# A change to a kernel

A Trainium2 kernel in raw Bass. Each change is traced through the code before it is run; then its result is given, and at the end why.

## The inputs

From the reference program:

~~~python
D_MODEL = 1024
BATCH = 1
SEQ = 256
DEPTH = 2
HEAD_DIM = 64
D_RNN = D_MODEL // 2
H_RNN = D_RNN // HEAD_DIM
RNN_BLOCK = D_RNN // H_RNN
CONV_W = 4
RG_C = 8.0
H_FOX = (D_MODEL // 2) // HEAD_DIM
FOX_W = H_FOX * HEAD_DIM
H_SB = D_MODEL // HEAD_DIM
SB_W = H_SB * HEAD_DIM
D_FF = 11 * D_MODEL // 4
Q_BLOCK = 128
RMS_EPS = 1e-6
N_EVEN = (DEPTH + 1) // 2
N_ODD = DEPTH // 2
HY_IN = 2 * D_RNN + 3 * FOX_W + H_FOX
HY_MIX = D_RNN + FOX_W
GRID_W = 64
CTX_LEN = 256
A_HEADS = 8
A_KV_HEADS = 2
A_WINDOW = 128
A_BLOCK = 128
B_HEADS = 8
NA_ROWS = 8
NA_COLS = 16
QA_W = A_HEADS * HEAD_DIM
KVA_W = A_KV_HEADS * HEAD_DIM
QKVB_W = B_HEADS * HEAD_DIM
EVEN_SPLITS = (QA_W, QA_W + KVA_W, QA_W + 2 * KVA_W, QA_W + 2 * KVA_W + QKVB_W, QA_W + 2 * KVA_W + 2 * QKVB_W)
EVEN_IN = QA_W + 2 * KVA_W + 3 * QKVB_W
EVEN_OUT = (A_HEADS + B_HEADS) * HEAD_DIM
C_HEADS = 16
C_Q_RANK = 384
C_KV_RANK = 256
C_NOPE = 64
C_ROPE = 32
C_V = 64
C_IN = C_Q_RANK + C_KV_RANK + C_ROPE
def setup_inputs(seed=0):
    out = dict(first_inputs(seed))
    for name, value in second_inputs(seed + 1).items():
        if name != "x":
            out[name + "_2"] = value
    return out
def setup_inputs(seed=0):
    import zlib
    import numpy as np
    out = dict(_drawn_inputs(seed))
    spreads = {}
    factors = {'rg_conv_b': 2.921,
     'rg_gate_b': 8.0,
     'fox_qk_norm': 4.707,
     'norm_mix_2': 8.0,
     'a_q_norm_2': 8.0,
     'a_k_norm_2': 8.0,
     'a_sink_2': 8.0,
     'b_q_norm_2': 8.0,
     'b_k_norm_2': 8.0,
     'b_rpb_2': 8.0,
     'o_qa_norm_2': 8.0,
     'o_kva_norm_2': 7.807,
     'o_qn_nope_2': 8.0,
     'o_qn_rope_2': 8.0,
     'o_kn_nope_2': 8.0,
     'o_kn_rope_2': 8.0}
    for name, (base, spread) in spreads.items():
        noise = np.random.default_rng([zlib.crc32(name.encode()), seed]).standard_normal(out[name].shape)
        drawn = base * np.exp(spread * noise) if base else spread * noise
        out[name] = jnp.asarray(drawn.astype(out[name].dtype))
    for name, factor in factors.items():
        out[name] = (out[name] * factor).astype(out[name].dtype)
    return out
~~~

## The kernel

This version passes the check below. Parts that the changes do not touch are left out, as marked.

~~~python
from contextlib import ExitStack
import numpy as np
import concourse.bass as bass
from concourse import mybir
ALU = mybir.AluOpType
ACT = mybir.ActivationFunctionType
F32 = mybir.dt.float32
F32R = mybir.dt.float32r
AX_X = mybir.AxisListType.X
P = 128
D = 1024
DC = D // P
T = 256
# ... lines 14 to 24 left out
GRID = 64
NA_COLS = 16
_VECS = [("ffn_norm", 32), ("mix_norm", 16), ("conv_w", 16), ("conv_b", 4), ("gate_b", 8), ("lam", 4),
         ("fox_g", 2), ("fox_fb", 1), ("norm_mix", 16), ("norm_mlp", 16), ("a_qn", 1), ("a_kn", 1),
         ("b_qn", 1), ("b_kn", 1), ("qa_norm", 3), ("kva_norm", 2), ("qn", 2), ("kn", 2),
         ("ada_b", 96), ("cond", 16), ("sink", 8)]
VOFF, _n = {}, 0
for _name, _w in _VECS:
# ... lines 33 to 39 stand in the diff
def weight_plan():
    return [("ffn_in0", 22, SLOT), ("ffn_out0", 16, FH * P), ("hy_in", 10, SLOT), ("hy_out", 4, SLOT),
# ... lines 42 to 44 left out
            ("mlp_in0", 8, SLOT), ("mlp_out0", 8, SLOT), ("mlp_in1", 8, SLOT), ("mlp_out1", 8, SLOT),
            ("o_in", 3, SLOT), ("o_up", 5, SLOT), ("o_out", 4, SLOT),
            ("mlp_in2", 16, SLOT), ("mlp_out2", 16, SLOT)]
def build(nc, ap):
    with ExitStack() as ctx:
        def sb(name, shape, dt=F32):
            return ctx.enter_context(nc.sbuf_tensor(name, shape, dt))
        def sem(name):
            return ctx.enter_context(nc.semaphore(name))
        x = sb("x_res", [P, DC, TJ])
        h_both = sb("h_both", [P, 2, DC, TJ], F32R)
        hh, hl = h_both[:, 0, :, :], h_both[:, 1, :, :]
        raw = [sb(f"raw{i}", [P, SLOT]) for i in range(2)]
        wh = [sb(f"w_hi{i}", [P, SLOT], F32R) for i in range(2)]
        wl = [sb(f"w_lo{i}", [P, SLOT], F32R) for i in range(2)]
        scr = sb("scratch", [P, 4096])
        small = sb("small", [P, 64])
        vecs = sb("vecs", [P, NV])
        base_c = sb("base_c", [P, 2 * P + 2])
        mods = sb("mods", [P, 96, 2])
        gmod = sb("gmod", [P, 6, DC])
        cond_s = sb("cond_silu", [P, DC, 32])
        ada_part = sb("ada_part", [P, 64])
        n_blk = sb("norm_blk", [P, 6 * T])
        n_sq = n_blk[:, 0:TJ].rearrange("p (a b) -> p a b", a=2)
        n_acc, n_root, n_inv, n_add = (n_blk[:, k * T:(k + 1) * T] for k in range(2, 6))
        ffn_gl, ffn_ul = n_sq[:, 0, :], n_sq[:, 1, :]
        st_small = sb("step_small", [P, 64])
        e_tmp = sb("rope_tmp", [P, T])
# ... lines 74 to 79 stand in the diff
        gh, gl = g_both[:, 0, :], g_both[:, 1, :]
        arena = nc.alloc_sbuf_tensor_at("arena", [P, 16384], F32, offset=at)
        assert int(nc.sbuf_base) <= at - 4 * SLOT
        psum = ctx.enter_context(nc.psum_tensor("psum", [P, 8, 512], F32))
# ... lines 84 to 98 left out
        cs = Carve(scr)
        s_buf, p_buf, pt_buf = cs(2, 512), cs(3, 512), cs(2, 512)
        row_t = cs(512)
        cs2 = Carve(scr)
        sq_buf, tmp_buf = cs2(2, 512), cs2(4, 256)
        cs5 = Carve(scr)
# ... lines 105 to 110 stand in the diff
        f_qk, f_v, u_pad, gate_t = ch_(8, T), ch_(2, 512), ch_(4, 260), ch_(4, T)
        xc, ra, ia, th = ch_(4, T), ch_(4, T), ch_(4, T), ch_(4, T)
# ... lines 113 to 133 left out
        cst = Carve(scr)
        st_p, st_pt = cst(4, TJ), cst(4, TJ)
        h_sq = scr[:, 0:2 * TJ].rearrange("p (a b) -> p a b", a=2)
        e_sq = n_blk[:, 0:2 * TJ].rearrange("p (a b) -> p a b", a=2)
        e_row = n_blk[:, 2 * TJ:3 * TJ]
# ... lines 139 to 155 left out
        b_diag = scr[:, 2560:3072].rearrange("p (a b) -> p a b", a=4)
        b_t = scr[:, 3072:4096].rearrange("p (a b) -> p a b", a=4)
        NORMS = [dict(layer=0, which=0, name="norm_mix", cols=slice(T, TJ), slot=0, adds=7, r_bank=6,
                      items=[(c, 1) for c in range(DC)],
                      sq=[scr[:, 1792 + T * n:1792 + T * n + T] for n in range(2)], acc=scr[:, 2304:2304 + T]),
                 dict(layer=0, which=0, name="norm_mix", cols=slice(0, T), slot=0, adds=7, r_bank=6,
                      items=[(c, 0) for c in range(DC)], sq=[n_sq[:, n, :] for n in range(2)], acc=n_acc),
                 dict(layer=0, which=1, name="norm_mlp", cols=slice(0, TJ), slot=2, adds=7, r_bank=6,
                      items=[(c, w) for c in range(DC) for w in range(2)], sq=[e_sq[:, n, :] for n in range(2)], acc=e_row),
                 dict(layer=1, which=0, name="norm_mix", cols=slice(0, TJ), slot=4, adds=7, r_bank=3,
                      items=[(c, w) for w in range(2) for c in range(DC)], sq=[e_sq[:, n, :] for n in range(2)], acc=e_row),
                 dict(layer=1, which=1, name="norm_mlp", cols=slice(0, T), slot=0, adds=6, r_bank=6,
# ... lines 168 to 176 left out
        def vec(name, i=0, rows=P):
            return vecs[0:rows, VOFF[name] + i:VOFF[name] + i + 1]
# ... lines 179 to 194 left out
        ada_loaded = sem("ada_loaded")
        ada_done = sem("ada_done")
        gate_done, gate_low, gate_sum = sem("gate_done"), sem("gate_low"), sem("gate_sum")
        up_low, ffn_made = sem("up_low"), sem("ffn_made")
# ... lines 199 to 204 stand in the diff
        bank_free = sem("bank_free")
        tanh_done = sem("tanh_done")
# ... lines 207 to 230 left out
        b_diag_made, b_spread, b_t_made, b_hi_made = (sem("b_diag_made"), sem("b_spread"), sem("b_t_made"),
# ... lines 232 to 245 left out
        def wait(eng, s, v):
            if isinstance(v, int) and v <= 0:
                return
            eng.wait_ge(s, v)
        def loop(eng, n, body, peel):
            for i in range(int(peel)):
                body(i)
            if n > peel:
                with eng.Fori(int(peel), n) as i:
                    body(i)
        def pick(t, i, cols):
            if isinstance(i, int):
                return t[:, i, cols]
            return t[:, bass.ds(i, 1), cols].rearrange("p a b -> p (a b)")
        def flat(t, start, size):
            return t[:, start:start + size] if isinstance(start, int) else t[:, bass.ds(start, size)]
# ... lines 262 to 265 left out
            def n(self, name, by=0):
                self.k[name] = self.k.get(name, 0) + by
                return self.k[name]
# ... lines 269 to 359 left out
        def even_order():
            def unit(n):
# ... lines 362 to 413 left out
        V_SIDE = {0: 4, 1: 5, 2: 6, 3: 7}
# ... lines 415 to 480 left out
        def _(sp):
            sp.dma_start(vecs[:], ap["vecs"]).then_inc(vecs_loaded, 16)
            p, off = 0, 0
            for name, n, width in weight_plan():
                panels = ap["weights"][off:off + n * P * width].rearrange("(n p w) -> n p w", p=P, w=width)
                def load(j, s, base=p, panels=panels, width=width):
                    wait(sp, lo_ready, 2 * (base + j - 1))
                    src = panels[j] if isinstance(j, int) else panels[bass.ds(j, 1)].rearrange("n p w -> (n p) w")
# ... lines 489 to 511 left out
        def _(pool):
            def ada_load(k):
                wait(pool, ada_done, k)
                src = ap["ada"][k] if isinstance(k, int) else ap["ada"][bass.ds(k, 1)].rearrange("n p w -> (n p) w")
                pool.dma_start(raw_a[:], src).then_inc(ada_loaded, 16)
            def ada_loads(first, end):
                if first == 0:
                    ada_load(0)
                with pool.Fori(max(first, 1), end) as k:
                    ada_load(k)
            pool.wait_ge(lat_loaded[3], 16)
# ... lines 523 to 538 stand in the diff
            def hi(s, turn, e, w, between=None):
                act.wait_ge(raw_loaded[s], 16 * turn)
                wait(act, gemm_done, e)
# ... lines 542 to 545 left out
            def hi_next(rel, i, per_iter, e, w, between=None):
                base = pos.p + rel + 1
                if not isinstance(i, int) or base + per_iter * i <= LAST_PANEL:
# ... lines 549 to 571 left out
            def b_root(n):
                job = NORMS[n]
                act.wait_ge(b_summed, n + 1)
                nc.scalar.activation(small[:, 16:16 + job["tiles"]].unsqueeze(2),
                                     psum[:, job["bank"]:job["bank"] + job["tiles"], 0:1], ACT.Sqrt,
                                     bias=small[:, 40:41]).then_inc(b_rooted, 1)
            def b_hi(n, items):
                job = NORMS[n]
                for i in items:
                    (c, w), g = job["items"][i], job["n_item"] + i
                    col = 48 * job["layer"] + 24 * job["which"] + c
                    act.wait_ge(b_t_made, g + 1)
                    nc.scalar.activation(hh[:, c, who_cols(w)], b_t[:, g % 4, :], ACT.Identity,
                                         bias=mods[:, col, w:w + 1]).then_inc(b_hi_made, 1)
            def stage(n, per_iter, ev, units, extra=None, peel=0, last=False, w=SLOT, lead=None, then=None):
                def body(i, last_turn=False):
                    for j in range(per_iter):
                        at_end = last_turn and j == per_iter - 1
                        leads = lead if isinstance(i, int) and i == 0 and j == 0 else None
# ... lines 591 to 604 left out
            def swiglu(i, j):
# ... lines 606 to 615 left out
                nc.scalar.activation(ffn_t[:, j, :], ffn_a[:, j, :], ACT.Tanh, scale=0.5).then_inc(tanh_done, 1)
# ... lines 617 to 648 left out
            def tell(s, out, in_, func, **kw):
                nc.scalar.activation(out, in_, func, **kw).then_inc(s, 1)
# ... lines 651 to 741 left out
            def stick_pair(k):
                if k < 8:
                    for h in (2 * k, 2 * k + 1):
                        act.wait_ge(sb_z_in, h + 1)
                        nc.scalar.activation(sb_e[:, h % 2, :], sb_e[:, h % 2, :], ACT.Exp, scale=-1.0).then_inc(sb_e_done, 1)
# ... lines 747 to 754 left out
            def step_slot(k, first, end):
# ... lines 756 to 761 left out
                if k < end:
# ... lines 763 to 767 left out
                    for n, (m, t, col) in enumerate(s["jobs"]):
                        nc.scalar.activation(st_p[:, 2 * (k % 2) + m, col:col + s["L"]], psum[:, 2 + m, col:col + s["L"]],
                                             ACT.Exp, bias=st_small[:, z + n:z + n + 1],
                                             accum_out=st_small[:, 8 + z + n:9 + z + n]).then_inc(st_exp, 1)
# ... lines 772 to 818 left out
            def latent():
                unit_of = {}
                for what, k in latent_order():
# ... lines 822 to 867 left out
                    elif what == "out":
# ... lines 869 to 871 left out
                        if k == 4:
                            nc.scalar.preload_act_table_set("sqrt_and_others")
# ... lines 874 to 887 left out
            cond = vecs[:, VOFF["cond"]:VOFF["cond"] + 16]
            ask(ACT.Tanh, small[:, 24:40], cond, scale=0.5)
            for f in range(4):
# ... lines 891 to 894 left out
                elif f == 2:
                    for what, k in stick_order():
                        if what == "proj":
                            stage(1, 1, 1, 1, lead=(lambda: square_one(7)) if k == (0, 0) else None)
                            if k == (0, 0):
                                nc.scalar.preload_act_table_set("natural_log_exp_and_others")
# ... lines 901 to 907 left out
            def final_square(i, j):
                c = 2 * i + j
                if c:
# ... lines 911 to 916 stand in the diff
            act.wait_ge(bank_free, pos.u + 2)
            b_square(3, 7)
# ... lines 919 to 922 left out
        def _(dve):
# ... lines 924 to 930 left out
            def step(ins):
                after(do(ins))
# ... lines 933 to 956 left out
            def stage(n, per_iter, ev, units, evac, peel=0, last=False, w=SLOT, split=False):
                def body(i, last_turn=False):
                    for j in range(per_iter):
                        at_end = last_turn and j == per_iter - 1
                        already = split and isinstance(i, int) and i == 0 and j == 0
                        if not (at_end and last) and not already:
                            lo_next(j, i, per_iter, SLOT if at_end else w)
                        evac(i, j)
# ... lines 965 to 969 left out
                pos.p += n * per_iter
                pos.e += ev * n * per_iter
# ... lines 972 to 979 stand in the diff
                                    ALU.subtract).then_inc(g_ready, 1)
                def up(n, j, u):
                    dve.wait_ge(up_low, n + 1)
                    V.tensor_tensor(e_tmp[:], psum[:, UP + u % 2, 0:T] if isinstance(u, int) else
                                    psum[:, UP + (pos.u + j) % 2, 0:T], ffn_ul, ALU.add).then_inc(bank_free, 1)
                    freed(u)
                    dve.wait_ge(ffn_seq, n + 1)
                    V.tensor_tensor(ffn_g[:, j, :], ffn_u[:], e_tmp[:], ALU.mult).then_inc(ffn_made, 1)
                def evac(i, j):
                    peeled = isinstance(i, int) and i == 0
                    first = peeled and j == 0
                    u = pos.u + 2 * i + j
                    n, c = n0 + 2 * i + j, 2 * i + j
                    b = (pos.u + j) % 2
                    if first:
                        inverse_norm()
                    else:
                        up(n - 1, 1 - j, u - 1)
                    dve.wait_ge(gate_low, n + 1)
                    V.tensor_tensor(n_add, psum[:, FFN_FIRST if first else b, 0:T], ffn_gl, ALU.add).then_inc(gate_sum, 1)
                    dve.wait_ge(gate_sum, n + 1)
                    V.tensor_tensor(ffn_a[:, j, :], n_add, n_inv, ALU.mult).then_inc(scaled_a, 1)
                    if not first:
                        low(n - 1, 1 - j, c - 1)
                    dve.wait_ge(tanh_done, n + 1)
                    if not first:
# ... lines 1006 to 1015 stand in the diff
                return evac, last
            def ada_turn(k):
                dve.wait_ge(ada_done, k + 1)
                V.transpose(ada_part[:], psum[:, ADA_BANK, 0:64]).then_inc(ada_turned, 1)
            def ada_add(k):
                dve.wait_ge(ada_turned, k + 1)
                m = mods[:, 2 * k:2 * k + 2, :] if isinstance(k, int) else mods[:, bass.ds(2 * k, 2), :]
                c0 = VOFF["ada_b"] + 2 * k
# ... lines 1024 to 1029 stand in the diff
            def accumulate(c):
                dve.wait_ge(n_sq_made, pos.n("sqn") + c + 1)
                if c == 0:
                    ins = V.tensor_copy(n_acc, n_sq[:, 0, :])
                else:
                    ins = V.tensor_tensor(n_acc, n_acc, n_sq[:, c % 2, :], ALU.add)
# ... lines 1036 to 1048 left out
            def inverse_columns():
                dve.wait_ge(n_turned, pos.n("turned", 1))
                step(V.tensor_copy(small[:, 16:18].unsqueeze(2),
                                   psum[:, 7, T:T + 16].rearrange("p (a b) -> p a b", a=2)[:, :, 0:1]))
            def ffn_out(f, gain):
# ... lines 1054 to 1060 stand in the diff
                            b_add(0, c)
                    if f == 3 and q >= 7:
                        if q < 15:
# ... lines 1064 to 1071 stand in the diff
                        V.scalar_tensor_tensor(n_add, psum[:, (pos.u + c) % 2, 0:T], 0.25, n_inv, ALU.mult,
                                               ALU.mult).then_inc(bank_free, 1)
                        freed(pos.u + c)
                        V.tensor_tensor(x[:, c, 0:T], x[:, c, 0:T], n_add, ALU.add).then_inc(x_new, 1)
                        dve.wait_ge(x_new, pos.n("xn", 1))
                        if gain:
                            prepare(c, gain(c))
                            if c:
# ... lines 1080 to 1087 stand in the diff
                    accumulate(7)
                    prepared()
# ... lines 1090 to 1092 left out
            def pair_out(k, u, gain, ps=None):
# ... lines 1094 to 1096 left out
                V.tensor_tensor(xs, ps, xs, ALU.add).then_inc(bank_free, 1)
# ... lines 1098 to 1108 left out
            inv_rows = n_inv.unsqueeze(1).broadcast_to([P, 2, T])
            inv_cols = small[:, 16:18].unsqueeze(2).broadcast_to([P, 2, T])
# ... lines 1111 to 1120 left out
            def proj(units, by=None, before=None):
# ... lines 1122 to 1125 left out
                for unit in units:
                    evac_copies(unit(pos.u % 2), pos.e + 1, by)
# ... lines 1128 to 1140 left out
            cond = vecs[:, VOFF["cond"]:VOFF["cond"] + 16]
            dve.wait_ge(from_act, pos.n("ask", 1))
            step(V.scalar_tensor_tensor(small[:, 24:40], small[:, 24:40], 1.0, cond, ALU.add, ALU.mult))
# ... lines 1144 to 1150 stand in the diff
                pos.n("g", 22)
                pos.n("fseq", 22)
# ... lines 1153 to 1175 left out
            def hybrid():
                halves = lambda b: psum[:, b, :].rearrange("p (a b) -> p a b", a=2)
                lam = vecs[:, VOFF["lam"]:VOFF["lam"] + 4]
                u_, w_, q_, sp4 = small[:, 44:48], small[:, 48:52], small[:, 52:56], small[:, 56:60]
                cw = lambda j, c: vec("conv_w", 4 * j + c)
                step(V.tensor_scalar(small[:, 24:32], vecs[:, VOFF["gate_b"]:VOFF["gate_b"] + 8], 0.5, None, ALU.mult))
# ... lines 1182 to 1192 left out
                for what, k in hybrid_dve_order():
# ... lines 1194 to 1196 left out
                    if what in ("proj", "evac") or what == "half" and k[1] == 1:
# ... lines 1198 to 1207 left out
                    elif what == "lam" and k == 1:
                        dve.wait_ge(h_lam_in, 1)
                        step(V.tensor_scalar(w_, u_, 1.0, None, ALU.add))
                        step(V.tensor_scalar(sp4, w_, -1.0, 1e-30, ALU.add, ALU.max))
# ... lines 1212 to 1310 left out
            def stick_pair(k):
                if k < 8:
                    wait(dve, sb_w_done, 2 * k - 2)
                    for h in (2 * k, 2 * k + 1):
                        dve.wait_ge(sb_z_done, h + 1)
                        z = sb_z[:, h % 4, :]
                        step(V.scalar_tensor_tensor(z, psum[:, 2 + h % 2, 0:384], HD ** -0.5, s_mask[:],
                                                    ALU.mult, ALU.add))
                        V.scalar_tensor_tensor(sb_e[:, h % 2, :], z, -1.0, z, ALU.mult, ALU.max).then_inc(sb_z_in, 1)
                if 1 <= k <= 8:
                    for h in (2 * k - 2, 2 * k - 1):
                        dve.wait_ge(sb_i_done, h + 1)
                        V.tensor_tensor(sb_z[:, h % 4, :], psum[:, 4 + h % 2, 0:384], sb_z[:, h % 4, :],
                                        ALU.add).then_inc(sb_i_in, 1)
                if k < 8:
                    for h in (2 * k, 2 * k + 1):
                        dve.wait_ge(sb_e_done, 4 * k + 3 + h % 2)
                        V.scalar_tensor_tensor(sb_n[:, h % 2, :], sb_z[:, h % 4, :], 0.0, sb_e[:, h % 2, :], ALU.max,
                                               ALU.add).then_inc(sb_n_in, 1)
# ... lines 1330 to 1359 left out
            def mod(layer, what, c, who):
                return mods[:, 48 * layer + 8 * what + c, who:who + 1]
            def derive(layer, which, name, who, slot):
                c0 = 48 * layer + 8 * (1 + 3 * which)
                g = vecs[:, VOFF[name] + 8 * layer:VOFF[name] + 8 * layer + 8]
# ... lines 1365 to 1371 stand in the diff
                dve.wait_ge(b_sq_made, 8 * n + c + 1)
                if c == 0:
                    ins = V.tensor_copy(job["acc"], job["sq"][0])
                else:
                    ins = V.tensor_tensor(job["acc"], job["acc"], job["sq"][c % 2], ALU.add)
                ins.then_inc(b_acc_done, 1)
                dve.wait_ge(b_acc_done, job["n_acc"] + c + 1)
            def b_inverse(n):
# ... lines 1380 to 1383 left out
                for t in range(job["tiles"]):
                    V.tensor_scalar(b_diag[:, t, :], ident, r[:, t:t + 1], float(D), ALU.mult,
                                    ALU.mult).then_inc(b_diag_made, 1)
            def b_scale(n, i):
                job = NORMS[n]
                (c, w), g = job["items"][i], job["n_item"] + i
                dve.wait_ge(b_spread, n + 1)
# ... lines 1391 to 1395 left out
            def b_low(n, i):
# ... lines 1397 to 1399 left out
                V.scalar_tensor_tensor(hl[:, c, who_cols(w)], b_t[:, g % 4, :],
                                       mod(job["layer"], 3 * job["which"], c, w), hh[:, c, who_cols(w)].bitcast(F32),
                                       ALU.add, ALU.subtract).then_inc(hc_ready if w else hl_ready, 1)
# ... lines 1403 to 1411 left out
            def gated_unit(c, bank, e, u, layer, what, joint):
                dve.wait_ge(gemm_done, e)
                m = 48 * layer + 8 * what + c
                for who in range(2 if joint else 1):
                    cols = slice(T * who, T * who + T)
                    g = mods[:, m, who:who + 1] if isinstance(c, int) else \
                        mods[:, bass.ds(m, 1), who:who + 1].rearrange("p a b -> p (a b)")
                    xs = pick(x, c, cols)
                    ins = V.scalar_tensor_tensor(xs, psum[:, bank, cols], g, xs, ALU.mult, ALU.add)
                ins.then_inc(bank_free, 1)
                freed(u)
            def step_shift(k):
# ... lines 1424 to 1433 left out
                if s["kind"] == "a":
                    o = VOFF["sink"] + c
                    sink = vecs[:, o:o + 5:4].unsqueeze(2).broadcast_to(wide)
                    nsink = st_small[:, 48 + c:48 + c + 5:4].unsqueeze(2).broadcast_to(wide)
                    pair = lambda v: v.rearrange("p (a b) -> p a b", a=2)
                    step(V.scalar_tensor_tensor(pair(nm), pair(mx), -1.0, nsink, ALU.mult, ALU.min))
                    V.tensor_tensor(pair(sn), pair(nm), sink, ALU.add).then_inc(st_shifted, 1)
# ... lines 1441 to 1471 left out
            def even():
# ... lines 1473 to 1477 left out
                def bias_piece(n):
# ... lines 1479 to 1482 left out
                    V.tensor_tensor(heads, heads, col_mask.unsqueeze(1).broadcast_to([P, 2, T]),
                                    ALU.add).then_inc(e_bias_ready, 1)
# ... lines 1485 to 1496 left out
                for what, k in even_order():
# ... lines 1498 to 1521 left out
                    elif what == "rope":
# ... lines 1523 to 1526 left out
                        V.tensor_tensor(e_qk[:, k, 0:T], e_qk[:, k, 0:T], e_tmp[:], ALU.add).then_inc(e_roped, 1)
# ... lines 1528 to 1553 left out
                V.tensor_tensor(flat(gl, dst, 512), mlp_g[:], flat(gh, dst, 512).bitcast(F32),
                                ALU.subtract).then_inc(g_ready, 1)
                dve.wait_ge(g_ready, gn)
# ... lines 1557 to 1570 stand in the diff
                        b_add(3, k - 2)
                    gated_unit(k, (pos.u + j) % 2, pos.e + k + 1, pos.u + k, 0, 5, True)
                stage(4, 2, 1, 2, evac_out, peel=4 if final else 0)
                if final:
                    b_add(3, 6)
            def mlp_latent():
                fb, gb = pos.n("fseq"), pos.n("g")
                def evac(i, j):
                    k = 2 * i + j
                    relu2((pos.u + j) % 2, pos.e + k + 1, pos.u + k, k * 512, fb + 2 * k, gb + k + 1,
                          isinstance(i, int) and i == 0 and j == 0)
                stage(8, 2, 1, 2, evac, peel=1, split=True)
                pos.n("fseq", 32)
                pos.n("g", 16)
                def evac_out(i, j):
                    if j % 2:
# ... lines 1587 to 1590 left out
                        g = mods[:, m, 0:1] if isinstance(k, int) else \
                            mods[:, bass.ds(m, 1), 0:1].rearrange("p a b -> p (a b)")
                        xs = pick(x, k, slice(0, T))
                        wide_seq(V.scalar_tensor_tensor(xs, psum[:, bank, T:TJ], g, xs, ALU.mult, ALU.add), k)
                        V.scalar_tensor_tensor(xs, psum[:, bank, 0:T], g, xs, ALU.mult, ALU.add).then_inc(bank_free, 1)
                        freed(pos.u + k)
                stage(4, 4, 1, 2, evac_out, last=True)
            def latent():
                step(V.tensor_scalar(st_small[:, 58:60], vecs[:, VOFF["qn"]:VOFF["qn"] + 2], MQ ** -0.5, None, ALU.mult))
# ... lines 1600 to 1608 left out
                for what, k in latent_order():
# ... lines 1610 to 1648 left out
                    elif what == "rope":
# ... lines 1650 to 1658 left out
                        V.tensor_tensor(v, v, t, ALU.add).then_inc(e_roped, 1)
# ... lines 1660 to 1681 left out
            dve.wait_ge(ada_in, ADA_PANELS)
# ... lines 1683 to 1690 left out
        def _(pe):
# ... lines 1692 to 1721 left out
            def two_chunks(out, s, c0=0):
                for m in range(2):
                    ins = product(out[:, m * T:(m + 1) * T],
                                  [(*wtile(s, k, m, 2 * P), hh[:, k, c0:c0 + T], hl[:, k, c0:c0 + T])
# ... lines 1726 to 1760 left out
            def turn_inverse():
                pe.wait_ge(n_inv_done, pos.n("norms"))
                for t in range(2):
                    ins = nc.tensor.transpose(psum[:, 7, T + 8 * t:T + 8 * t + 8], n_inv[0:8, t * P:(t + 1) * P],
# ... lines 1765 to 1778 stand in the diff
                stage(11, 2, 1, 2, into, peel=1)
                gb = pos.n("g", 22) - 22
                pe.wait_ge(g_ready, gb + 11)
                def out_of(i, j, s):
# ... lines 1783 to 1786 left out
                    for k in range(FH):
                        a, g0 = k * P, (half * FH + k) * T
                        first, last = half == 0 and k == 0, half == 1 and k == FH - 1
                        if isinstance(i, int) and j == 1:
                            pe.wait_ge(g_ready, gb + FH + k + 1)
                        mm(out, wh[s][:, a:a + P], gh[:, g0:g0 + T], start=first, stop=False)
# ... lines 1793 to 1806 stand in the diff
                for c in range(DC):
                    for q in range(4):
                        r = 32 * q
                        own = raw_a[:, c * T:(c + 1) * T].rearrange("p (a b) -> p a b", a=2)[:, :, r:r + 32]
                        ins = mm(psum[r:r + 32, ADA_BANK, 0:64], cond_s[:, c, :], own, start=c == 0, stop=c == DC - 1,
                                 tile_position=(0, r))
                ins.then_inc(ada_done, 1)
# ... lines 1814 to 1824 left out
            def b_broadcast(n):
                job = NORMS[n]
                c0 = job["cols"].start
                if n > 1:
                    keep_clock(3, psum[:, 7, 0:T])
                for t in range(job["tiles"]):
                    pe.wait_ge(b_diag_made, job["n_diag"] + t + 1)
                    ins = mm(psum[:, job["r_bank"], c0 + t * P:c0 + (t + 1) * P], mean_w, b_diag[:, t, :], start=True,
                             stop=True)
                ins.then_inc(b_spread, 1)
# ... lines 1835 to 1841 left out
            def unit():
# ... lines 1843 to 1851 left out
            def chunk_unit(s, m, width, n, kc=DC, src=(hh, hl), k0=0, col=None):
                a0 = m * P if col is None else col
                out = unit()
# ... lines 1855 to 1857 left out
            def token_tiles(s, tiles, col, cols, width):
                out = unit()
# ... lines 1860 to 1904 left out
            def hybrid():
                spread_of = {}
                for what, k in hybrid_order():
                    if what == "proj" or what == "half" and k[1] == 0:
                        s = take()
                    if what == "proj":
                        if k in (6, 7):
                            token_tiles(s, (0, 1), 0, 2 * P, 2 * P)
                        else:
                            (two_chunks if k else first_chunks)(unit(), s).then_inc(gemm_done, 1)
# ... lines 1915 to 2021 left out
            def stick():
                u0 = pos.u
                for what, k in stick_order():
                    if what == "proj":
                        s = take()
                        if k[1] < 2:
                            (two_chunks if k != (0, 0) else first_chunks)(unit(), s).then_inc(gemm_done, 1)
# ... lines 2029 to 2256 left out
            def latent():
# ... lines 2258 to 2261 left out
                for what, k in latent_order():
# ... lines 2263 to 2304 left out
                    elif what == "v":
# ... lines 2306 to 2313 left out
                        out, made = (psum[:, V_SIDE[k], :], v_made) if k in V_SIDE else (unit(), gemm_done)
                        tile = slice(t * P, (t + 1) * P)
                        cols = [slice(kk * D + half * TJ, kk * D + half * TJ + TJ) for kk in range(2)]
                        product(out, [(kv_of(lat_hi, kk)[:, tile], kv_of(lat_lo, kk)[:, tile], wh[s][:, cols[kk]],
                                       wl[s][:, cols[kk]]) for kk in range(2)]).then_inc(made, 1)
# ... lines 2319 to 2415 left out
EV, _e = {}, 0
for _name, _n, _w in weight_plan():
    EV[_name] = _e
# ... lines 2419 to 2424 left out
def _panel(w, c0, c1):
    k = w.shape[0] // P
    out = w[:, c0:c1].reshape(k, P, c1 - c0).transpose(1, 0, 2).reshape(P, -1)
    pad = SLOT - out.shape[1]
    return np.pad(out, ((0, 0), (0, pad))) if pad > 0 else out
def _weights(i):
# ... lines 2431 to 2477 left out
    parts["mlp_out2"] = [_panel(w2[1][half * 2048:(half + 1) * 2048], P * c, P * (c + 1))
# ... lines 2479 to 2481 left out
    for name, n, w in weight_plan():
        assert len(parts[name]) == n, name
        for a in parts[name]:
            assert a.shape == (P, w), (name, a.shape)
            flat[at:at + P * w] = a.reshape(-1)
            at += P * w
    return flat
def _vectors(i):
    v = np.zeros((P, NV), np.float32)
    def put(name, a):
        v[:a.shape[0], VOFF[name]:VOFF[name] + a.shape[1]] = a
    two = lambda a: np.concatenate([a, a])[:, None]
    put("ffn_norm", _cols(i["ffn_norm"].reshape(-1), 32))
    put("mix_norm", _cols(i["mix_norm"].reshape(-1), 16))
    put("conv_w", _cols(i["rg_conv_w"][0].reshape(-1), 16))
    put("conv_b", _cols(i["rg_conv_b"][0], 4))
    put("gate_b", _cols(i["rg_gate_b"][0].reshape(-1), 8))
    put("lam", _cols(i["rg_lambda"][0], 4))
    put("fox_g", np.concatenate([two(i["fox_qk_norm"][0, 0]), two(i["fox_qk_norm"][0, 1])], axis=1))
    put("fox_fb", i["fox_fgate_b"][0][:, None])
    put("norm_mix", _cols(i["norm_mix_2"].reshape(-1), 16))
    put("norm_mlp", _cols(i["norm_mlp_2"].reshape(-1), 16))
# ... lines 2504 to 2507 left out
    for name, a in (("qn", "q"), ("kn", "k")):
        put(name, np.stack([np.tile(i[f"o_{a}n_nope_2"][0], 2), np.tile(i[f"o_{a}n_rope_2"][0], 4)], axis=1))
    put("ada_b", _cols(i["ada_b_2"].reshape(-1), 96))
    cond = np.stack([i["c_2"][0], i["c_ctx_2"]], axis=-1)
    put("cond", cond.reshape(DC, P, 2).transpose(1, 0, 2).reshape(P, 16))
    put("sink", np.broadcast_to(i["a_sink_2"][0], (P, 8)))
# ... lines 2514 to 2528 left out
def _join(*parts):
    out = []
    for a in parts:
        a = np.asarray(a, np.float32).reshape(a.shape[0], -1)
        out.append(np.pad(a, ((0, P - a.shape[0]), (0, 0))))
    return np.ascontiguousarray(np.concatenate(out, axis=1))
# ... lines 2535 to 2540 left out
    return sel, bsel
def _arrays(i):
# ... lines 2543 to 2550 stand in the diff
    for r in range(P):
        if r % 32 < 2:
            who[r, r % 32] = 1.0
    out["base_c"] = _join(np.eye(P), np.full((P, P), 1.0 / D), who)
# ... lines 2555 to 2563 left out
    wf = i["hy_w_in"][0][:, 2560:2568].reshape(DC, P, 8).transpose(1, 0, 2)
# ... lines 2565 to 2569 left out
    out["sb_c"] = _join(np.concatenate([m0, m1], axis=1), tri, -np.ones((P, P)))
# ... lines 2571 to 2576 left out
    c0 = np.clip(cq - NA_COLS // 2, 0, GRID - NA_COLS)
    ok = (cq[None, :] >= c0[:, None]) & (cq[None, :] < c0[:, None] + NA_COLS)
    out["even_m"] = _join(by_tile(np.abs(q - k) <= 128), np.tile(np.where(ok, 0.0, NEG), (2, 4)))
    pad = np.pad(i["b_rpb_2"][0], ((0, 0), (0, 0), (GRID - NA_COLS, GRID - NA_COLS)))
    r, c = (a.reshape(2, P).T[:, :, None] for a in (np.arange(T) // GRID, np.arange(T) % GRID))
    kr, kc = np.arange(T) // GRID, np.arange(T) % GRID
    rel = pad[:, kr - r + 7, kc - c + GRID - 1]
    out["rpb"] = np.ascontiguousarray(rel.transpose(1, 2, 0, 3).reshape(P, -1))
# ... lines 2585 to 2600 left out
def kernel(**inputs):
# ... lines 2602 to 2611 left out
    return np.ascontiguousarray(y.transpose(1, 0, 2).reshape(D, T).T.reshape(1, T, D))
~~~

## The check

Each version is built for the chip and then run in the instruction-level simulator with its race detector on. The run must end, and the outputs must be finite and agree with the reference within bounds. A version can fail by a data race, a semaphore race, a deadlock, NaN or inf, wrong values, a read of memory that it has not written, or a refusal by the build. The simulator fills memory that was never written with NaN and refuses most reads of bytes that still belong to an earlier tile.

## Change 1, to the kernel above

~~~diff
--- before.py
+++ after.py
@@ -33,7 +33,8 @@
     VOFF[_name] = _n
     _n += _w
 NV = _n
-ADA_PANELS = 48
+ADA_PANELS = 24
+MOD_PANELS = 24
 ADA_BANK = 2
 FIRST = 4
 FFN_FIRST, UP = 3, 4
@@ -74,6 +75,7 @@
         creg = sb("const_region", [P, 2800])
         ARENA = 4 * 16384
         at = int(nc.sbuf_usable_end) // 64 * 64 - ARENA - 64
+        mod_part = sb("mod_part", [P, 4])
         raw_a = nc.alloc_sbuf_tensor_at("raw_ada", [P, SLOT], F32, offset=at - 4 * SLOT)
         ya_hi = nc.alloc_sbuf_tensor_at("y_high", [P, 4, TJ], F32R, offset=at - 4 * SLOT)
         g_both = nc.alloc_sbuf_tensor_at("g_both", [P, 2, 8192], F32R, offset=at)
@@ -105,6 +107,7 @@
         ffn_a, ffn_t, ffn_g, ffn_u = cs5(2, 256), cs5(2, 256), cs5(2, 256), cs5(256)
         cs3 = Carve(scr)
         mlp_r, mlp_g = cs3(512), cs3(512)
+        cond_row = [scr[:, 1024:1024 + D], n_blk[:, 0:D]]
         cs4 = Carve(scr)
         sb_z, sb_e, sb_n = cs4(4, 384), cs4(2, 384), cs4(2, 384)
         ch_ = Carve(arena)
@@ -199,6 +202,7 @@
         v_made, v_scaled = sem("v_made"), sem("v_scaled")
         ada_turned = sem("ada_turned")
         ada_in = sem("ada_in")
+        cond_loaded, cond_tanh, mod_made = sem("cond_loaded"), sem("cond_tanh"), sem("mod_made")
         hi_ready = sem("hi_ready")
         lo_ready = sem("lo_ready")
         gemm_done = sem("gemm_done")
@@ -523,16 +527,23 @@
             ada_loads(0, 12)
             pool.wait_ge(gemm_done, EV["hy_in"])
             pool.dma_start(arena[:, fc0:fc1], ap["fox_c"]).then_inc(phase_loaded[0], 16)
-            ada_loads(12, 34)
+            ada_loads(12, 23)
             pool.wait_ge(gemm_done, EV["sb_in"])
             pool.dma_start(arena[:, sc0:sc1], ap["sb_c"]).then_inc(phase_loaded[1], 16)
             pool.dma_start(creg[:, 0:NCE], ap["even_c"]).then_inc(phase_loaded[2], 16)
-            ada_loads(34, ADA_PANELS)
+            ada_loads(23, ADA_PANELS)
             pool.wait_ge(gemm_done, EV["e_in"])
             pool.dma_start(arena[:, ac0:ac1], ap["even_m"]).then_inc(phase_loaded[2], 16)
             pool.dma_start(b_bias.rearrange("p a b c -> p (a b c)"), ap["rpb"]).then_inc(bias_loaded, 16)
             pool.wait_ge(st_y, 16)
             pool.dma_start(creg[:, 0:NCM], ap["latent_c"]).then_inc(phase_loaded[3], 16)
+            pool.wait_ge(gemm_done, EV["mlp_in0"])
+            pool.dma_start(cond_row[0], ap["cond_b"][0]).then_inc(cond_loaded, 16)
+            pool.wait_ge(b_spread, 3)
+            pool.dma_start(cond_row[1], ap["cond_b"][1]).then_inc(cond_loaded, 16)
+            with pool.Fori(ADA_PANELS, ADA_PANELS + MOD_PANELS) as k:
+                pool.wait_ge(ada_in, k)
+                pool.dma_start(raw_a[:], ap["ada"][bass.ds(k, 1)].rearrange("n p w -> (n p) w")).then_inc(ada_loaded, 16)
         @block.scalar
         def _(act):
             pos = Pos()
@@ -911,6 +922,11 @@
                     act.wait_ge(bank_free, pos.u + c + 2)
                     b_square(3, c - 1)
             stage(4, 2, 2, 4, peel=1, lead=lambda: b_root(2), then=lambda: b_hi(2, range(2 * DC)))
+            act.wait_ge(cond_loaded, 32)
+            for who in range(2):
+                tell(cond_tanh, psum[:, 2 + 2 * who:4 + 2 * who, :].rearrange("p a b -> p (a b)"), cond_row[who],
+                     ACT.Tanh, scale=0.5)
+            nc.scalar.preload_act_table_set("sqrt_and_others")
             stage(4, 2, 1, 2)
             stage(4, 2, 2, 4)
             stage(4, 2, 1, 2, extra=final_square, peel=4)
@@ -972,8 +988,8 @@
                 pos.u += units * n
             def freed(u):
                 dve.wait_ge(bank_free, u + 3)
-            def swiglu_evac():
-                n0, ab = pos.n("unit"), pos.n("ada", 11) - 11
+            def swiglu_evac(f):
+                n0, ab = pos.n("unit"), 11 * f
                 def low(n, j, c):
                     dve.wait_ge(g_hi_done, n + 1)
                     V.tensor_tensor(flat(gl, c * T, T), ffn_g[:, j, :], flat(gh, c * T, T).bitcast(F32),
@@ -1006,10 +1022,11 @@
                         dve.wait_ge(ffn_made, n)
                     V.scalar_tensor_tensor(ffn_u[:], ffn_t[:, j, :], 1.0, ffn_a[:, j, :], ALU.add,
                                            ALU.mult).then_inc(ffn_seq, 1)
-                    if j == 0:
-                        ada_turn(ab + i)
-                    else:
-                        ada_add(ab + i)
+                    if f < 2:
+                        if j == 0:
+                            ada_turn(ab + i)
+                        else:
+                            ada_add(ab + i)
                 def last():
                     up(n0 + 21, 1, pos.u - 1)
                     low(n0 + 21, 1, 21)
@@ -1024,6 +1041,26 @@
                 b = vecs[:, c0:c0 + 2] if isinstance(k, int) else vecs[:, bass.ds(c0, 2)]
                 V.tensor_tensor(m, ada_part.rearrange("p (a b) -> p a b", a=2)[:, :, 0:2],
                                 b.unsqueeze(2).broadcast_to([P, 2, 2]), ALU.add).then_inc(ada_in, 1)
+            def cond_rows():
+                dve.wait_ge(cond_tanh, 2)
+                for who in range(2):
+                    step(V.scalar_tensor_tensor(cond_row[who], psum[:, 2 + 2 * who:4 + 2 * who, :].rearrange("p a b -> p (a b)"),
+                                                1.0, cond_row[who], ALU.add, ALU.mult))
+            def mod_panel(k, made, both):
+                n = 2 if both else 1
+                dve.wait_ge(ada_loaded, 16 * k + 16)
+                for h in range(2):
+                    for who in range(n):
+                        V.scalar_tensor_tensor(psum[:, 4:6, :].rearrange("p a b -> p (a b)"), raw_a[:, h * D:h * D + D], 0.5,
+                                               cond_row[who], ALU.mult, ALU.mult,
+                                               accum_out=mod_part[:, 2 * h + who:2 * h + who + 1]).then_inc(mod_made, 1)
+                        dve.wait_ge(mod_made, made + n * h + who + 1)
+                m = mods[:, 2 * k:2 * k + 2, 0:n] if isinstance(k, int) else mods[:, bass.ds(2 * k, 2), 0:n]
+                c0 = VOFF["ada_b"] + 2 * k
+                b = vecs[:, c0:c0 + 2] if isinstance(k, int) else vecs[:, bass.ds(c0, 2)]
+                V.tensor_tensor(m, mod_part.rearrange("p (a b) -> p a b", a=2)[:, :, 0:n],
+                                b.unsqueeze(2).broadcast_to([P, 2, n]), ALU.add).then_inc(ada_in, 1)
+                dve.wait_ge(ada_in, k + 1)
             def wide_seq(ins, n):
                 ins.then_inc(cross_added, 1)
                 dve.wait_ge(cross_added, n + 1)
@@ -1054,7 +1091,7 @@
                 for q in range(16):
                     lo_next(q, 0, 1, SLOT if q == 15 else FH * P)
                     if f == 3 and q == 0:
-                        dve.wait_ge(ada_in, 24)
+                        dve.wait_ge(ada_in, 22)
                         b_gains(0)
                     if f == 3 and q < 2:
                         for c in range(4 * q, min(4 * q + 4, 7)):
@@ -1064,8 +1101,8 @@
                             b_scale(0, q - 7)
                         if q > 7:
                             b_low(0, q - 8)
-                    if f == 3 and q % 4 == 1:
-                        ada_turn(44 + q // 4)
+                    if f == 3 and q in (1, 5):
+                        ada_turn(22 + q // 4)
                     if q % 2:
                         c = q // 2
                         dve.wait_ge(gemm_done, pos.e + q + 1)
@@ -1080,8 +1117,8 @@
                                 accumulate(c - 1)
                         elif c:
                             b_add(1, c - 1)
-                    if f == 3 and q % 4 == 3:
-                        ada_add(44 + q // 4)
+                    if f == 3 and q in (3, 7):
+                        ada_add(22 + q // 4)
                     if f == 3 and q == 5:
                         b_inverse(0)
                 if gain:
@@ -1144,7 +1181,7 @@
             tell_pe(V.tensor_scalar(cond_s[:, :, 0:2], small[:, 24:40].rearrange("p (a b) -> p a b", b=2), 0.5, None,
                                     ALU.mult))
             def ffn(f, gain):
-                evac, flush = swiglu_evac()
+                evac, flush = swiglu_evac(f)
                 stage(11, 2, 1, 2, evac, peel=1)
                 flush()
                 pos.n("unit", 22)
@@ -1365,7 +1402,7 @@
                 step(V.scalar_tensor_tensor(gmod[:, slot, :], mods[:, c0:c0 + 8, who], 1.0, g, ALU.add, ALU.mult))
             def b_gains(n):
                 job = NORMS[n]
-                for w in range(2):
+                for w in range(1 if n == 4 else 2):
                     derive(job["layer"], job["which"], job["name"], w, job["slot"] + w)
             def b_add(n, c):
                 job = NORMS[n]
@@ -1557,14 +1594,23 @@
             def mlp_joint(final):
                 fb, gb = pos.n("fseq"), pos.n("g")
                 def evac(i, j):
+                    if final:
+                        k = 2 * i + j
+                        mod_panel(ADA_PANELS + 8 + k, 32 + 2 * k, False)
                     for m in range(2):
                         k = 4 * i + 2 * j + m
                         relu2((pos.u + m) % 2, pos.e + k + 1, pos.u + k, k * 512, fb + 2 * k, gb + k + 1)
                 stage(4, 2, 2, 4, evac, peel=int(not final), split=not final)
                 pos.n("fseq", 32)
                 pos.n("g", 16)
+                if not final:
+                    cond_rows()
                 def evac_out(i, j):
                     k = 2 * i + j
+                    if final:
+                        mod_panel(ADA_PANELS + 16 + k, 48 + 2 * k, False)
+                    else:
+                        mod_panel(ADA_PANELS + k, 4 * k, True)
                     if final and k == 0:
                         b_gains(3)
                     if final and k > 1:
@@ -1765,14 +1811,14 @@
                                               ident[0:8, 0:8])
                 ins.then_inc(n_turned, 1)
             def ffn(f):
-                ab = pos.n("ada", 11) - 11
+                ab = 11 * f
                 def into(i, j, s):
                     bank(pos.u + 2 * i + j)
                     if isinstance(i, int) and i == 0 and j == 0:
                         first_wide(s)
                     else:
                         wide_chunks((pos.u + j) % 2, s)
-                    if j == 0:
+                    if j == 0 and f < 2:
                         if isinstance(i, int) and i == 0 and f == 0:
                             told()
                         ada(ab + i)
@@ -1793,14 +1839,14 @@
                         mm(out, wh[s][:, a:a + P], gl[:, g0:g0 + T], start=False, stop=False)
                         ins = mm(out, wl[s][:, a:a + P], gh[:, g0:g0 + T], start=False, stop=last)
                     ins.then_inc(gemm_done, 1)
-                    if f == 3 and j == 1:
-                        ada(44 + i)
+                    if f == 3 and j == 1 and i < 2:
+                        ada(22 + i)
                     if f == 3 and (i, j) == (1, 0):
                         b_sums(0)
                     if f == 3 and (i, j) == (1, 2):
                         b_broadcast(0)
                 stage(4, 4, 1, 2, out_of, peel=4 if f == 3 else 1)
-                pe.wait_ge(ada_in, ab + 11 + (4 if f == 3 else 0))
+                pe.wait_ge(ada_in, (11, 22, 22, 24)[f])
             def ada(k):
                 pe.wait_ge(ada_loaded, 16 * k + 16)
                 wait(pe, ada_turned, k)
@@ -2543,8 +2589,10 @@
     q, k = np.arange(T)[:, None], np.arange(T)[None, :]
     by_tile = lambda m: np.where(m, 0.0, NEG).astype(np.float32).reshape(2, P, T).transpose(1, 0, 2)
     out = {"weights": _weights(i), "vecs": _vectors(i)}
-    out["ada"] = np.stack([_panel(i["ada_w_2"][layer], 2 * P * k, 2 * P * (k + 1))
-                           for layer in range(2) for k in range(24)])
+    by_row = i["ada_w_2"][1].T.reshape(MOD_PANELS, 2, P, D).transpose(0, 2, 1, 3).reshape(MOD_PANELS, P, 2 * D)
+    out["ada"] = np.concatenate([np.stack([_panel(i["ada_w_2"][0], 2 * P * k, 2 * P * (k + 1))
+                                           for k in range(ADA_PANELS)]), by_row])
+    out["cond_b"] = np.ascontiguousarray(np.stack([np.broadcast_to(v, (P, D)) for v in (i["c_2"][0], i["c_ctx_2"])]))
     for name, a in (("x_lat", i["x"][0]), ("x_ctx", i["ctx_2"][0])):
         out[name] = np.ascontiguousarray(a.T.reshape(DC, P, T).transpose(1, 0, 2))
     who = np.zeros((P, 2), np.float32)
~~~

### Trace

1. Hunks in diff order.
   - `ADA_PANELS` goes from 48 to 24, and `MOD_PANELS = 24` is new.
   - `mod_part` [P,4] is new. `cond_row` aliases scr 1024:2048 and n_blk 0:1024.
   - Semaphores `cond_loaded`, `cond_tanh` and `mod_made` are added.
   - Pool: ada loads are split 0–12, 12–23 and 23–24. Two condition DMAs and a loop loading panels 24..47 into `raw_a` follow.
   - ACT: two Tanh into banks 2–3 and 4–5, then a table preload.
   - DVE: ada work stays in ffn 0 and 1 and in ffn 3 at q 1, 3, 5, 7. `cond_rows` and `mod_panel` (PSUM banks 4–5) are new.
   - DVE: the q==0 wait becomes 22, and `b_gains(4)` derives one column set.
   - PE: matching ada calls and waits.
   - Host: layer 1 weights stored by row, and `cond_b`.

2. Ada counts. `ab = 11 * f` gives panels 0..10 at f=0 and 11..21 at f=1. For f=3, PE calls `ada(22 + i)` at j==1, i<2, so q=1 and q=5. DVE turns `22 + q // 4` at q=1,5 (22, 23) and adds at q=3,7 (22, 23). PE waits (11,22,22,24), equal to the totals. The q==0 wait of 22 is met after f=1. `b_gains(0)` reads columns 8..15, from panels 4..7. The counts agree.

3. Could Pool block in its new order? Load 11 waits `ada_done` 11, reached in ffn 0. Load 22 waits 22, reached in ffn 1. Pool then waits `gemm_done` at sb_in, after ffn 2, which needs no panel. Load 23 waits `ada_done` 23, produced at ffn 3 q=1 from panel 22, already loaded. Its add at q=7 raises `ada_in` to 24. No cycle.

4. Waits lost with ada work in ffn 2 and 3. `ffn_u` is written with `.then_inc(ffn_seq, 1)` and read in `up` after `dve.wait_ge(ffn_seq, n + 1)`. `n_add` is guarded by `gate_sum`, and PE's output banks by `bank(...)`. None of these relied on `ada_turned`.

5. Is `cond_row[0]` free when loaded? The range held `st_p` in even attention. Pool waits `gemm_done` at EV["mlp_in0"], so all e_out products, which consume the attention output, are done. In the MLPs `mlp_r` and `mlp_g` occupy scr 0:1024, `b_diag` 2560:3072 and `b_t` 3072:4096. None meets 1024:2048. Its last reader is the final out-stage panel, before latent.

6. Is `cond_row[1]` free? n_blk 0:1024 is `e_sq`; `e_row` starts at 1024. Norm 2 squares there, and `b_spread` reaches 3 only after PE consumed the diagonals DVE made from norm 2's sums. Norm 3 squares there again through `b_square(3, c - 1)` in the last stage, after `bank_free` waits. Of the panels, only `both=True` ones read `cond_row[1]`, and those are in the first MLP's out stage, earlier in DVE order. The overlap closes.

7. Condition rows. ACT waits `cond_loaded` 32, the total of both DMAs, so an intermediate count cannot pass it. Tanh writes banks 2–5 while MLP units use banks 0 and 1 (`(pos.u + m) % 2`), `keep_clock` uses 7 and norm 2's spread uses 6. Earlier attention use of 2–5 precedes Pool's `gemm_done` wait. DVE waits `cond_tanh` 2 and then writes (tanh+1)*c, each `step` self-waiting. The factor 0.5 in `mod_panel` completes silu. The Trainium skill's PSUM page requires a 4-byte dtype for ACT and DVE writes; these are F32. The preload returns the Sqrt table before norm 3.

8. Could banks 4–5 be hit by two engines during `mod_panel`? ACT's write precedes `cond_tanh` 2. DVE writes the banks only after `cond_rows`. Norm 3 spreads into bank 3, and its sums need squares of finished units; its sum bank is in left-out lines, but the last panel write precedes gated unit 7, on which those sums depend. No overlap follows.

9. `mod_made` by hand. First MLP, k=0: waits 1,2,3,4. k=3: 13..16. k=7: 29..32. Final in stage starts at `32 + 2 * k`: k=0 waits 33,34 and k=7 waits 47,48. Final out starts at 48: k=0 49,50 and k=7 63,64. Every accumulator write is therefore complete before `mod_part` is read. The closing `dve.wait_ge(ada_in, k + 1)` protects reuse of it and later reads of `mods`.

10. `raw_a` reuse. Load 24 waits `ada_in` 24, then DVE waits `ada_loaded` 400, the 25th load. Load 47 waits `ada_in` 47. Each load follows the previous panel's reads, which finished before its `ada_in`. `ya_hi` shares these bytes: its even-attention reads end before the mlp_in0 wait, and latent comes after panel 47. In each stage DVE waits only on a load whose sole gate is the preceding `ada_in`, so no cycle forms.

11. Layout and coverage. The transpose gives panel k, partition p, half h the weight row for column 256k+128h+p, matching `mods[:, 2k+h]`. `mod_part` index 2h+who matches `a=2`. Panels 24..31 write columns 48..63 for both conditions, which norm 3 needs. Panels 32..47 write 64..95 for condition 0 only. Norm 4 covers columns 0:T, its gain loop is cut to one, and `mlp_latent` reads `0:1`. The latent output is left out, as are norm 4's items; nothing printed reads condition 1 there.

12. Space. The tensors before `mod_part` total 137832 bytes with SLOT 2048 and TJ 512; with 16 more, 137848. With the roughly 208 KiB usable that the Trainium skill's SBUF page gives, `at - 4 * SLOT` is 212992-65536-64-64 rounded, less 8192, near 139,136. About 1.3 KB remains. The exact usable end is not printed, but 16 bytes is small.

13. Operand legality. `scalar_tensor_tensor` takes two SBUF inputs, both starting at partition 0, and writes F32 PSUM over two adjacent banks. The condition update has one PSUM input, within the PSUM page's limit. `accum_out` on this op must sum the products; the Trainium skill does not say so for this op by name, which leaves some doubt.

14. Weighing. No fault is found on any schedule. The riskiest access is the repeated `raw_a` load over the bytes of `ya_hi` and of the previous panel, closed by `pool.wait_ge(ada_in, k)` after the `gemm_done` wait. Residual risk lies in the accumulator form and the unprinted latent output. The forecast is a pass.

Verdict before the run: it passes the check (chance of passing: 82 in 100).

### Result

The version passed the check. It also gave the right result on a Trainium2 chip.

## Why change 1 passed

A near version failed with a data race:

~~~text
RaceCondition: Single-core race (core 0)
WRITE(psum) without proper synchronization with prior op WRITE(psum) which is DVE instruction #1880, but this WRITE is only synchronized with DVE instructions through #1877.
[cut]
~~~

From that version to this one:

~~~diff
--- before.py
+++ after.py
@@ -1055,8 +1055,8 @@
                                                cond_row[who], ALU.mult, ALU.mult,
                                                accum_out=mod_part[:, 2 * h + who:2 * h + who + 1]).then_inc(mod_made, 1)
+                        dve.wait_ge(mod_made, made + n * h + who + 1)
                 m = mods[:, 2 * k:2 * k + 2, 0:n] if isinstance(k, int) else mods[:, bass.ds(2 * k, 2), 0:n]
                 c0 = VOFF["ada_b"] + 2 * k
                 b = vecs[:, c0:c0 + 2] if isinstance(k, int) else vecs[:, bass.ds(c0, 2)]
-                dve.wait_ge(mod_made, made + 2 * n)
                 V.tensor_tensor(m, mod_part.rearrange("p (a b) -> p a b", a=2)[:, :, 0:n],
                                 b.unsqueeze(2).broadcast_to([P, 2, n]), ALU.add).then_inc(ada_in, 1)
@@ -1403,5 +1403,5 @@
             def b_gains(n):
                 job = NORMS[n]
-                for w in range(2):
+                for w in range(1 if n == 4 else 2):
                     derive(job["layer"], job["which"], job["name"], w, job["slot"] + w)
             def b_add(n, c):
~~~

The easiest place to break is the discarded product in `mod_panel`. Every `V.scalar_tensor_tensor(psum[:, 4:6, :]...` overwrites the same two PSUM banks, four times in a panel with `both` true and twice otherwise. Only `accum_out` is wanted, and each call has its own `mod_part` column.

The line that keeps it right is `dve.wait_ge(mod_made, made + n * h + who + 1)`, inside both loops. In the first panel it waits for 1, 2, 3 and 4, so each product write has completed before the next starts. The closing `dve.wait_ge(ada_in, k + 1)` separates panels.

The near version had only `dve.wait_ge(mod_made, made + 2 * n)` after the loops. That protected the read of `mod_part`, but not write against write in the banks. Its message reports a PSUM write after the PSUM write of DVE instruction #1880, synchronized only through #1877. The pair is likely two product writes of one panel.

The deciding rule comes from the message: program order on DVE alone does not order two writes to the same bytes for the checker. The Vector page supports the caution, saying that DRAIN is not a data-visibility fence, but it measures read after write. Whether the near version harms a chip is not run. The `b_gains` line that also differs touches no PSUM.

The trace in hindsight. The forecast was right. Step 9 recounted the deciding waits correctly (1 to 4 for the first panel, 33 and 34, 63 and 64), but credited them only with the read of `mod_part`. Step 8 asked only about two engines, so write after write by DVE in banks 4 and 5 was never tested, and step 14 named `raw_a` as the riskiest access.

Step 12 is false in "212992-65536-64-64 rounded, less 8192, near 139,136": the code subtracts 64 once, and 212992 is already a multiple of 64, giving 139200 under the assumed end. The room after 137848 is then 1352 bytes. Step 10 is too strong in "sole gate": load 24 also stands behind Pool's waits for `EV["mlp_in0"]` and `b_spread` 3, though norm 2 comes before the first `mod_panel`, so the conclusion that no cycle forms is unchanged.

The run settles the `accum_out` doubt of step 13 and the space doubt. Steps 8 and 11 rested partly on left-out lines for norm 3's sums, norm 4's items and the latent output.

To carry over. When a fused multiply with `accum_out` sends its unwanted product to a shared PSUM scratch, check that each write waits for the previous one even on the same engine. A single wait after the loop covers the accumulator's reader, not the repeated scratch writes.
